# Retiming the cross-attention sample path: key and value cache loads, masked scores, softmax and value products over the memory-projection steps

A Trainium2 kernel in Tile, reviewed for correctness before it was run.

## The reference

~~~python
import math
import jax, jax.numpy as jnp
from jax import lax
import numpy as np
D_MODEL = 2048
BATCH = 1
SEQ = 256
DEPTH = 1
DEC_BATCH = 8
DEC_SEQ = 4
PAST_LEN = 2048
PAGE_SIZE = 128
N_BRANCH = 3
D_BR = D_MODEL // 2
D_A = D_BR
H_A = 4
DH_A = D_A // H_A
CHUNK = 128
D_CONV = D_BR
CONV_K = 31
D_POOL = D_BR
POOL_WINDOWS = (2, 4, 8, 16)
N_POOL = len(POOL_WINDOWS)
G_POOL = D_POOL // N_POOL
POOL_PAST = max(POOL_WINDOWS) - 1
MEM_LEN = 256
X_HEADS = 4
X_HEAD_DIM = D_MODEL // X_HEADS
D_FF = 4 * D_MODEL
D_IN = 2 * D_A + 2 * D_CONV + D_POOL + N_BRANCH * D_MODEL
SPLITS = (D_A, 2 * D_A, 2 * D_A + 2 * D_CONV, 2 * D_A + 2 * D_CONV + D_POOL)
RMS_EPS = 1e-6
LN_EPS = 1e-5
kernel_name = "gated_hybrid_chunkmlp_conv_pool_decoder_step"
def rms_norm(x, g):
    xf = x.astype(jnp.float32)
    y = xf * lax.rsqrt(jnp.mean(xf * xf, axis=-1, keepdims=True) + RMS_EPS)
    return (y * g.astype(jnp.float32)).astype(x.dtype)
def layer_norm(x, g, b):
    xf = x.astype(jnp.float32)
    mu = jnp.mean(xf, axis=-1, keepdims=True)
    xc = xf - mu
    var = jnp.mean(xc * xc, axis=-1, keepdims=True)
    y = xc * lax.rsqrt(var + LN_EPS) * g.astype(jnp.float32) + b.astype(jnp.float32)
    return y.astype(x.dtype)
def chunk_mixer(u, v, ln_g, ln_b, w_s, b_s):
    u = jax.nn.gelu(u)
    v = layer_norm(jax.nn.gelu(v), ln_g, ln_b)
    B, S, _ = v.shape
    L = min(S, CHUNK)
    vh = v.reshape(B, S // L, L, H_A, DH_A)
    w = jnp.tril(w_s[:, :L, :L]).astype(v.dtype)
    mixed = jnp.einsum('hts,bcshd->bcthd', w, vh)
    mixed = mixed + jnp.transpose(b_s[:, :L]).astype(v.dtype)[None, None, :, :, None]
    return u * mixed.reshape(B, S, D_A), v
def conv_module(c, past, conv_w, conv_b, ln_g, ln_b):
    a, gt = jnp.split(c, 2, axis=-1)
    glu = a * jax.nn.sigmoid(gt)
    full = jnp.concatenate([past.astype(glu.dtype), glu], axis=1)
    out = lax.conv_general_dilated(
        full, conv_w.astype(full.dtype)[:, None, :], window_strides=(1,), padding='VALID',
        dimension_numbers=('NWC', 'WIO', 'NWC'), feature_group_count=D_CONV)
    out = out + conv_b.astype(out.dtype)
    y = jax.nn.silu(layer_norm(out, ln_g, ln_b))
    return y, full[:, -(CONV_K - 1):]
def pool_mixer(p, past, pos0, pool_w, pool_scale):
    B, S, _ = p.shape
    P = POOL_PAST
    full = jnp.concatenate([past.astype(p.dtype), p], axis=1)
    cs = jnp.cumsum(full.astype(jnp.float32), axis=1)
    cs = jnp.pad(cs, ((0, 0), (1, 0), (0, 0)))
    end = cs[:, P + 1:P + 1 + S]
    pos = pos0 + jnp.arange(S)
    outs = []
    for gi, w in enumerate(POOL_WINDOWS):
        sl = slice(gi * G_POOL, (gi + 1) * G_POOL)
        start = cs[:, P + 1 - w:P + 1 - w + S, sl]
        cnt = jnp.minimum(w, pos + 1).astype(jnp.float32)[None, :, None]
        outs.append((end[..., sl] - start) / cnt)
    pooled = jnp.stack(outs, axis=2)
    mixed = (pooled - p.reshape(B, S, N_POOL, G_POOL).astype(jnp.float32)).astype(p.dtype)
    y = jnp.einsum('bsgc,gcd->bsgd', mixed, pool_w.astype(p.dtype)).reshape(B, S, D_POOL)
    return y * pool_scale.astype(y.dtype), full[:, -P:]
def mem_kv(mem, g_mem, w_k, w_v):
    B, M, _ = mem.shape
    m = rms_norm(mem, g_mem)
    k = (m @ w_k).reshape(B, M, X_HEADS, X_HEAD_DIM)
    v = (m @ w_v).reshape(B, M, X_HEADS, X_HEAD_DIM)
    return k, v
def cross_attn(h, k, v, w_q, w_o):
    B, S, _ = h.shape
    q = (h @ w_q).reshape(B, S, X_HEADS, X_HEAD_DIM)
    s = jnp.einsum('bqhd,bkhd->bhqk', q, k.astype(q.dtype)).astype(jnp.float32) * (X_HEAD_DIM ** -0.5)
    pr = jax.nn.softmax(s, axis=-1).astype(q.dtype)
    o = jnp.einsum('bhqk,bkhd->bqhd', pr, v.astype(q.dtype)).reshape(B, S, D_MODEL)
    return o @ w_o
def decoder_layer(x, mk, mv, conv_past, pool_past, pos0,
                  g_mix, w_in, ln_v_g, ln_v_b, w_s, b_s, conv_w, conv_b, ln_c_g, ln_c_b,
                  pool_w, pool_scale, w_branch, w_out, g_xattn, w_xq, w_xo, g_mlp, w_up, w_down):
    B, S, _ = x.shape
    h = rms_norm(x, g_mix)
    z = h @ w_in
    u, v, c, p, gate = jnp.split(z, SPLITS, axis=-1)
    y_a, v_state = chunk_mixer(u, v, ln_v_g, ln_v_b, w_s, b_s)
    y_b, conv_state = conv_module(c, conv_past, conv_w, conv_b, ln_c_g, ln_c_b)
    y_c, pool_state = pool_mixer(p, pool_past, pos0, pool_w, pool_scale)
    ys = jnp.stack([y_a, y_b, y_c], axis=2)
    br = jnp.einsum('bsnc,ncd->bsnd', ys, w_branch)
    gates = jax.nn.sigmoid(gate.reshape(B, S, N_BRANCH, D_MODEL))
    merged = jnp.sum(gates * br, axis=2)
    x = x + merged @ w_out
    x = x + cross_attn(rms_norm(x, g_xattn), mk, mv, w_xq, w_xo)
    hm = rms_norm(x, g_mlp)
    x = x + jnp.square(jax.nn.relu(hm @ w_up)) @ w_down
    return x, v_state, conv_state, pool_state
def setup_inputs(seed: int = 0) -> dict:
    key = jax.random.key(seed)
    ks = iter(jax.random.split(key, 40))
    def nrm(shape, scale):
        return jax.random.normal(next(ks), shape, jnp.float32) * scale
    def gain(shape):
        return 1.0 + nrm(shape, 0.05)
    return {
        "x_prompt": nrm((BATCH, SEQ, D_MODEL), 1.0),
        "x_sample": nrm((DEC_BATCH, DEC_SEQ, D_MODEL), 1.0),
        "mem_prompt": nrm((BATCH, MEM_LEN, D_MODEL), 1.0),
        "cache_mem_k": nrm((DEPTH, DEC_BATCH, MEM_LEN, X_HEADS, X_HEAD_DIM), 1.0),
        "cache_mem_v": nrm((DEPTH, DEC_BATCH, MEM_LEN, X_HEADS, X_HEAD_DIM), 1.0),
        "state_conv": nrm((DEPTH, DEC_BATCH, CONV_K - 1, D_CONV), 0.5),
        "state_pool": nrm((DEPTH, DEC_BATCH, POOL_PAST, D_POOL), 1.0),
        "g_mix": gain((DEPTH, D_MODEL)),
        "w_in": nrm((DEPTH, D_MODEL, D_IN), D_MODEL ** -0.5),
        "ln_v_g": gain((DEPTH, D_A)),
        "ln_v_b": nrm((DEPTH, D_A), 0.02),
        "w_s": nrm((DEPTH, H_A, CHUNK, CHUNK), CHUNK ** -0.5),
        "b_s": 1.0 + nrm((DEPTH, H_A, CHUNK), 0.1),
        "conv_w": nrm((DEPTH, CONV_K, D_CONV), CONV_K ** -0.5),
        "conv_b": nrm((DEPTH, D_CONV), 0.02),
        "ln_c_g": gain((DEPTH, D_CONV)),
        "ln_c_b": nrm((DEPTH, D_CONV), 0.02),
        "pool_w": nrm((DEPTH, N_POOL, G_POOL, G_POOL), G_POOL ** -0.5),
        "pool_scale": 1.0 + nrm((DEPTH, D_POOL), 0.1),
        "w_branch": nrm((DEPTH, N_BRANCH, D_BR, D_MODEL), D_BR ** -0.5),
        "w_out": nrm((DEPTH, D_MODEL, D_MODEL), D_MODEL ** -0.5),
        "g_xattn": gain((DEPTH, D_MODEL)),
        "g_mem": gain((DEPTH, D_MODEL)),
        "w_xq": nrm((DEPTH, D_MODEL, D_MODEL), D_MODEL ** -0.5),
        "w_xk": nrm((DEPTH, D_MODEL, D_MODEL), D_MODEL ** -0.5),
        "w_xv": nrm((DEPTH, D_MODEL, D_MODEL), D_MODEL ** -0.5),
        "w_xo": nrm((DEPTH, D_MODEL, D_MODEL), D_MODEL ** -0.5),
        "g_mlp": gain((DEPTH, D_MODEL)),
        "w_up": nrm((DEPTH, D_MODEL, D_FF), D_MODEL ** -0.5),
        "w_down": nrm((DEPTH, D_FF, D_MODEL), D_FF ** -0.5),
        "g_final": gain((D_MODEL,)),
    }
def reference(x_prompt, x_sample, mem_prompt, cache_mem_k, cache_mem_v, state_conv, state_pool,
              g_mix, w_in, ln_v_g, ln_v_b, w_s, b_s, conv_w, conv_b, ln_c_g, ln_c_b,
              pool_w, pool_scale, w_branch, w_out, g_xattn, g_mem, w_xq, w_xk, w_xv, w_xo,
              g_mlp, w_up, w_down, g_final):
    xp, xs = x_prompt, x_sample
    Bp = xp.shape[0]
    mk_p, mv_p, conv_p, pool_p = [], [], [], []
    conv_s, pool_s, chunk_s = [], [], []
    for l in range(DEPTH):
        lw = (g_mix[l], w_in[l], ln_v_g[l], ln_v_b[l], w_s[l], b_s[l], conv_w[l], conv_b[l],
              ln_c_g[l], ln_c_b[l], pool_w[l], pool_scale[l], w_branch[l], w_out[l],
              g_xattn[l], w_xq[l], w_xo[l], g_mlp[l], w_up[l], w_down[l])
        mk, mv = mem_kv(mem_prompt, g_mem[l], w_xk[l], w_xv[l])
        zc = jnp.zeros((Bp, CONV_K - 1, D_CONV), xp.dtype)
        zp = jnp.zeros((Bp, POOL_PAST, D_POOL), xp.dtype)
        xp, _, cp, pp = decoder_layer(xp, mk, mv, zc, zp, 0, *lw)
        mk_p.append(mk); mv_p.append(mv); conv_p.append(cp); pool_p.append(pp)
        xs, vs, cs, ps = decoder_layer(xs, cache_mem_k[l], cache_mem_v[l], state_conv[l],
                                       state_pool[l], PAST_LEN, *lw)
        conv_s.append(cs); pool_s.append(ps); chunk_s.append(vs)
    y_prompt = rms_norm(xp, g_final)
    y_sample = rms_norm(xs, g_final)
    new_mem_k_prompt = jnp.stack(mk_p)
    new_mem_v_prompt = jnp.stack(mv_p)
    new_conv_prompt = jnp.stack(conv_p)
    new_pool_prompt = jnp.stack(pool_p)
    new_conv_sample = jnp.stack(conv_s)
    new_pool_sample = jnp.stack(pool_s)
    new_chunk_v_sample = jnp.stack(chunk_s)
    return (y_prompt, y_sample, new_mem_k_prompt, new_mem_v_prompt, new_conv_prompt,
            new_pool_prompt, new_conv_sample, new_pool_sample, new_chunk_v_sample)
_drawn_inputs = setup_inputs
def setup_inputs(seed=0):
    import zlib
    import numpy as np
    out = dict(_drawn_inputs(seed))
    spreads = {}
    factors = {'ln_v_b': 2.923, 'conv_b': 4.705, 'ln_c_g': 3.214, 'ln_c_b': 8.0, 'g_xattn': 8.0}
    for name, (base, spread) in spreads.items():
        noise = np.random.default_rng([zlib.crc32(name.encode()), seed]).standard_normal(out[name].shape)
        drawn = base * np.exp(spread * noise) if base else spread * noise
        out[name] = __import__('jax').numpy.asarray(drawn.astype(out[name].dtype))
    for name, factor in factors.items():
        out[name] = (out[name] * factor).astype(out[name].dtype)
    return out
~~~

## The kernel before

This version passed the check below.

Parts that the change does not touch are left out, as marked.

~~~python
from contextlib import ExitStack
import concourse.bass as bass
import concourse.tile as tile
from concourse import mybir
from concourse.masks import make_identity
from concourse._compat import with_exitstack
F32 = mybir.dt.float32
F32R = mybir.dt.float32r
AF = mybir.ActivationFunctionType
ALU = mybir.AluOpType
AX = mybir.AxisListType
PSUM = bass.MemoryType.PSUM
DRAM = bass.MemoryType.DRAM
P = 128
DM = 2048
KT = DM // P
NP = 256
NS = 32
NT = NP + NS
NB = 8
DQ = 4
MEM = 256
CK = 31
PP = 15
WINDOWS = (2, 4, 8, 16)
RMS_EPS = 1e-6
LN_EPS = 1e-5
XSCALE = 512.0 ** -0.5
TOK = ((0, 128), (128, 128), (256, 32))
G_MIX, G_XATTN, G_MLP, G_FIN = 0, 16, 32, 48
CONV_B, LNC_G, LNC_B, POOL_S = 64, 72, 80, 88
# ... lines 32 to 41 left out
):
# ... lines 43 to 47 left out
    const = ctx.enter_context(tc.tile_pool(name="const", bufs=1))
    actp = ctx.enter_context(tc.tile_pool(name="actp", bufs=1))
    wpool = ctx.enter_context(tc.tile_pool(name="wpool", bufs=3))
    small = ctx.enter_context(tc.tile_pool(name="small", bufs=2))
    dram = ctx.enter_context(tc.tile_pool(name="dram", bufs=1, space=DRAM))
    x_scr = dram.tile([P, KT, NT], F32, name="x_scr")
    k_scr = dram.tile([MEM, DM], F32, name="k_scr")
    ps_pool = ctx.enter_context(tc.tile_pool(name="ps_pool", bufs=8, space=PSUM))
    def psum():
        t = ps_pool.tile([P, 512], F32, name="ps", tag="ps")
        return t
    ident = const.tile([P, P], F32, name="ident")
    make_identity(nc, ident)
    ones = const.tile([P, P], F32, name="ones")
    v_.memset(ones, 1.0)
    mhalf = const.tile([P, 3], F32, name="mhalf")
    v_.memset(mhalf, -0.5)
    r_mem = const.tile([P, 2], F32, name="r_mem")
    warm = const.tile([P, 3], F32, name="warm")
    s_.activation(warm, mhalf, AF.Copy, scale=1.0)
    gvec = const.tile([P, 96], F32, name="gvec")
    gmem = const.tile([P, 16], F32, name="gmem")
    gx = const.tile([P, 16], F32, name="gx")
    same = const.tile([P, 4, 32], F32, name="same")
# ... lines 72 to 74 left out
    def gcol(base, t):
        return gvec[:, base + t:base + t + 1]
    clock = [0, 0]
    pending = []
# ... lines 79 to 124 left out
    AHEAD = 2
    def load_w(c, pieces=1):
        w, k0, n0 = plan[c]
        raw = wpool.tile([P, 4, 512], F32, name="raw", tag="raw")
# ... lines 129 to 135 left out
    def split_w(i):
        raw = raws[i // 2]
        t0 = 2 * (i % 2)
        hi = wpool.tile([P, 2, 512], F32R, name="w_hi", tag="w_hi")
        lo = wpool.tile([P, 2, 512], F32R, name="w_lo", tag="w_lo")
        blocked = plan[i // 2][0] is w_xq
        n = 1 if i == 0 or blocked else 2
        for t in range(0, 2, n):
            dh, dl, src = hi[:, t:t + n], lo[:, t:t + n], raw[:, t0 + t:t0 + t + n]
# ... lines 145 to 158 left out
    def next_half(w, k0, n0):
# ... lines 160 to 162 left out
        advance(i)
        return halves.pop(i)
    def split_act(hi, lo, src):
        s_.copy(hi, src)
# ... lines 167 to 174 left out
    class Quarters:
# ... lines 176 to 178 left out
        def add(self):
            i = len(self.t)
            q_hi = actp.tile([P, 4, self.n], F32R, name=f"q_hi{i}", tag=f"q_hi{i}")
            q_lo = actp.tile([P, 4, self.n], F32R, name=f"q_lo{i}", tag=f"q_lo{i}")
            self.t.append((q_hi, q_lo))
        def hi(self, kt):
            return self.t[kt // 4][0][:, kt % 4, :]
        def lo(self, kt):
            return self.t[kt // 4][1][:, kt % 4, :]
    class Whole:
        def __init__(self, hi, lo):
            self.h, self.l = hi, lo
        def hi(self, kt):
            return self.h[:, kt, :]
        def lo(self, kt):
            return self.l[:, kt, :]
    def product(acc, act, hi, lo, kt, i, j, nkt):
        wh = hi[:, i, j * P:(j + 1) * P]
# ... lines 197 to 201 left out
    def proj(w, nkt, n0, act, evac, bg=0, w_k0=0, last=False):
        acc = [psum() for _ in range(4)]
        for kc in range(0, nkt, 4):
            if last and kc == nkt - 4:
# ... lines 206 to 210 left out
                tick()
                return
            for half in range(2):
                hi, lo = next_half(w, w_k0 + kc + 2 * half, n0)
# ... lines 215 to 239 left out
    def token_rstd(acc, n, eps):
# ... lines 241 to 243 left out
        ms = small.tile([P, 3], F32, name="ms")
        v_.tensor_scalar(ms[:, 0:2], st[:, 0:2], 1.0 / n, eps, ALU.mult, ALU.add)
        v_.tensor_scalar(ms[:32, 2:3], st[:32, 2:3], 1.0 / n, eps, ALU.mult, ALU.add)
        r = small.tile([P, 3], F32, name="r_tok")
        rpow(r[:, 0:2], ms[:, 0:2])
        rpow(r[:32, 2:3], ms[:32, 2:3])
        return r
    def token_diag(r):
        dg = small.tile([P, NT], F32, name="dg", tag="t288", bufs=4)
        for i, (t0, tn) in enumerate(TOK):
            v_.tensor_scalar(dg[:tn, t0:t0 + tn], ident[:tn, :tn], r[:tn, i:i + 1], None, ALU.mult)
        return dg
    def broadcast_tokens(dg):
        out = psum()
        for t0, tn in TOK:
            t_.matmul(out[:, t0:t0 + tn], ones[:tn, :], dg[:tn, t0:t0 + tn], start=True, stop=True)
        rb = small.tile([P, NT], F32, name="rb")
        v_.tensor_copy(rb, out[:, :NT])
        return rb
    def stats_later(acc, n, eps, box, start):
        def s1():
# ... lines 265 to 272 left out
    def t288(name):
        t = small.tile([P, NT], F32, name=name, tag="t288", bufs=4)
        return t
    def square_acc(acc, src, first):
        if first:
            s_.activation(acc, src, AF.Square)
        else:
            sq = t288("sq")
            s_.activation(sq, src, AF.Square)
            v_.tensor_tensor(acc, acc, sq, ALU.add)
    br = ExitStack()
    bp = br.enter_context(tc.tile_pool(name="branch", bufs=1))
    def sig(shape, name):
        t = bp.tile(shape, F32, name=name, tag="sig", bufs=5)
        return t
    gm_n = small.tile([16, P], F32, name="gm_n", tag="dgs")
    s_.dma_start(gm_n, g_mix[0].rearrange("(t p) -> t p", p=P))
    xs_ = x_sample.rearrange("b q d -> (b q) d")
    x_s = bp.tile([P, DM], F32, name="x_s", tag="u")
    x_p = []
    for cp in range(4):
# ... lines 294 to 298 left out
        if cp < 2:
            load_w(cp, 2 if cp == 0 else 1)
    vecn = bp.tile([96, P], F32, name="vecn", tag="tmpv")
    row = 0
    for vec in (g_mix, g_xattn, g_mlp, g_final, conv_b, ln_c_g, ln_c_b, pool_scale):
        src = vec[0] if len(vec.shape) == 2 else vec
        n = src.shape[0] // P
        g_.dma_start(vecn[row:row + n, :], src.rearrange("(t p) -> t p", p=P))
# ... lines 307 to 315 left out
    xT0 = [bp.tile([P, 8, NT], F32, name=f"xT0{i}", tag=("yh", "yl")[i]) for i in range(2)]
# ... lines 317 to 319 left out
    ss = small.tile([P, 3, 4], F32, name="ss")
    g_.memset(ss, 1.0)
    xbox = {}
    def x_of(kt):
        return xT0[kt // 8][:, kt % 8, :]
    def x_first(kt):
        pt = psum()
# ... lines 327 to 332 left out
    def x_squares(cp):
        for c in range(3):
            piece = x_p[cp][:, c, :] if c < 2 else x_s[:32, cp * 512:(cp + 1) * 512]
            rn = P if c < 2 else 32
            junk = small.tile([P, 512], F32, name="junk", tag="kn", bufs=3)
            s_.activation(junk[:rn], piece, AF.Square, accum_out=ss[:rn, c, cp:cp + 1])
    def x_rstd():
        ms = small.tile([P, 3], F32, name="ms")
        v_.reduce_sum(ms, ss, axis=AX.X)
        v_.tensor_scalar(ms, ms, 1.0 / DM, RMS_EPS, ALU.mult, ALU.add)
        r = small.tile([P, 3], F32, name="r_tok")
# ... lines 344 to 353 left out
    for i in range(7):
        for kt in (2 * i + 2, 2 * i + 3):
            later(max(0.5 * i, 1), lambda kt=kt: x_first(kt))
    for cp in range(4):
        later(2 + cp // 2, lambda cp=cp: x_squares(cp))
    later(4, x_rstd)
    later(5, lambda: xbox.update(rb=broadcast_tokens(xbox["dg"])))
    for kt in range(KT):
        later(6 + kt // 4 if kt < 8 else 8, lambda kt=kt: x_normed(kt))
    for i in range(2):
        later(9, lambda i=i: s_.dma_start(x_scr[:, 8 * i:8 * i + 8], xT0[i]))
    cwT = bp.tile([P, 8, CK], F32, name="cwT")
    glu = actp.tile([P, KT * NT], F32, name="glu", tag="xT")
    gp = glu[:, :8 * 286].rearrange("p (t n) -> p t n", t=8)
    gs = glu[:, 8 * 286:8 * 286 + 8 * 272].rearrange("p (t b n) -> p t b n", t=8, b=8)
    pf = bp.tile([P, KT * NT], F32, name="pf", tag="m")
# ... lines 370 to 402 left out
    wsn = bp.tile([P, 4, P], F32, name="wsn", tag="tmpv")
    wbd = bp.tile([32, 4, 32], F32, name="wbd")
    wT = bp.tile([P, 4, P], F32, name="wT")
    wTs = bp.tile([32, 4, 32], F32, name="wTs")
    bsB = bp.tile([P, 4, P], F32, name="bsB")
    invc = bp.tile([P, 4, 16], F32, name="invc")
# ... lines 409 to 412 left out
    def mixer_mask():
# ... lines 414 to 417 left out
        for gi, w in enumerate(WINDOWS):
            for t in range(w):
                dst = invc[:, gi, t:t + 1] if t < w - 1 else invc[:, gi, t:16]
                g_.memset(dst, 1.0 / (t + 1))
    def mixer_mask_small():
# ... lines 423 to 437 left out
    def smp(ap):
        return ap.rearrange("p (b q) -> p b q", q=DQ)
    cv = bp.tile([P, 8, NT], F32, name="cv", tag="cv")
    def tap(t, k):
        def go():
            o, i, wk = cv[:, t, :NP], gp[:, t, k:k + NP], cwT[:, t, k:k + 1]
            if k == 0:
                v_.tensor_scalar(o, i, wk, gcol(CONV_B, t), ALU.mult, ALU.add)
            else:
                v_.scalar_tensor_tensor(o, i, wk, o, ALU.mult, ALU.add)
        return go
    def taps_sample(t, hb):
        def go():
            win = gs[:, t, 4 * hb:4 * hb + 4, 0:DQ]
            win = bass.AP(tensor=win.tensor, offset=win.offset, ap=list(win.ap) + [[1, CK]])
            pr_ = small.tile([P, 16, CK], F32, name="pr_", tag="kn", bufs=3)
# ... lines 454 to 456 left out
            if hb == 1:
                v_.tensor_scalar(cv[:, t, NP:NT], cv[:, t, NP:NT], gcol(CONV_B, t), None, ALU.add)
        return go
    for half in range(2):
        def evac_a(j, acc, half=half):
            t = half * 4 + j
            if half == 0:
                rb = xbox["rb"]
                v_.tensor_tensor(gp[:, t, 30:286], acc[:, :NP], rb[:, :NP], ALU.mult)
                v_.tensor_tensor(gs[:, t, :, 30:34], smp(acc[:, NP:NT]), smp(rb[:, NP:NT]), ALU.mult)
                return
            s_.copy(gp[:, t, 30:286], acc[:, :NP])
            s_.copy(gs[:, t, :, 30:34], smp(acc[:, NP:NT]))
# ... lines 470 to 483 left out
    def rows_out(src, rows, put):
        def quarter(q4):
            rt = small.tile([32, 512], F32, name="rt", tag="kn", bufs=3)
# ... lines 487 to 493 left out
    def rows_out_sample(src, dst, r0):
        st = small.tile([P, 8, NS], F32, name="stg", tag="t288", bufs=4)
# ... lines 496 to 513 left out
    mix = bp.tile([P, 8, NT], F32, name="mix", tag="u")
    def pooled(t):
# ... lines 516 to 518 left out
        for lev in range(gi + 1):
# ... lines 520 to 522 left out
            nx = small.tile([P, PP + NP + NB * (PP + DQ)], F32, name="nx", tag="kn", bufs=3)
# ... lines 524 to 529 left out
        hd = small.tile([P, 16], F32, name="hd")
# ... lines 531 to 536 left out
    def new_y():
        y_hi = bp.tile([P, 8, NT], F32R, name="y_hi", tag="yh")
        y_lo = bp.tile([P, 8, NT], F32R, name="y_lo", tag="yl")
        return Whole(y_hi, y_lo)
    yc = new_y()
    pbox = {}
# ... lines 543 to 565 left out
    lnB = bp.tile([P, 2, 1024], F32, name="lnB", tag="m")
# ... lines 567 to 569 left out
    def v_normed(i):
# ... lines 571 to 573 left out
        st = small.tile([P, 2, 6], F32, name="bst")
# ... lines 575 to 580 left out
        mv = small.tile([P, 2], F32, name="mv")
        v_.bn_aggr(mv[:tn], st[:tn])
        ve = small.tile([P, 1], F32, name="ms1")
        v_.tensor_scalar(ve[:tn], mv[:tn, 1:2], LN_EPS, None, ALU.add)
        rs = small.tile([P, 1], F32, name="rs")
# ... lines 586 to 595 left out
    u = bp.tile([P, 8, NT], F32, name="u", tag="u")
# ... lines 597 to 608 left out
                         bsB[:, h:h + 1, :].to_broadcast([P, 2, P]), ALU.add)
        v_.tensor_tensor(smp(mx[:, NP:NT]), smp(pt[:, NP:NT]), bsB[:, h:h + 1, 0:DQ].to_broadcast([P, NB, DQ]), ALU.add)
        v_.tensor_tensor(u[:, t, :], u[:, t, :], mx, ALU.mult)
    for t in range(8):
        later(1 + t, lambda t=t: mixing(t))
    merged = bp.tile([P, KT, NT], F32, name="merged", tag="m")
    def gate(n, j):
        sg = sig([P, 4, NT], "sg")
        def evac_gate(i, acc):
            s_.activation(sg[:, i, :], acc, AF.Sigmoid)
        proj(w_in, KT, GATE0 + n * DM + j * 512, act, evac_gate, bg=2)
        return sg
    for j in range(4):
        sg = gate(2, j)
        def evac_c(i, acc, sg=sg, j=j):
            v_.tensor_tensor(merged[:, 4 * j + i, :], acc, sg[:, i, :], ALU.mult)
        proj(w_branch[2], 8, j * 512, yc, evac_c, bg=2)
    ya = new_y()
    for t in range(8):
        later(1 + t // 2, lambda t=t: split_act(ya.hi(t), ya.lo(t), u[:, t, :]))
    for j in range(4):
        sg = gate(0, j)
        def evac_b(i, acc, sg=sg, j=j):
            t = 4 * j + i
            gb = t288("gb")
            v_.tensor_tensor(gb, acc, sg[:, i, :], ALU.mult)
            v_.tensor_tensor(merged[:, t, :], merged[:, t, :], gb, ALU.add)
        proj(w_branch[0], 8, j * 512, ya, evac_b, bg=2)
    while background:
        background.pop(0)()
    cbox = {}
    cacc = small.tile([P, NT], F32, name="acc")
    cacc2 = small.tile([P, NT], F32, name="acc")
    def conv_sum():
        v_.tensor_tensor(cacc, cv[:, 0, :], cv[:, 1, :], ALU.add)
        for t in range(2, 8):
            v_.tensor_tensor(cacc, cacc, cv[:, t, :], ALU.add)
    def conv_mean():
        pm = psum()
        t_.matmul(pm[:, :NT], ones, cacc, start=True, stop=True)
        mb = t288("mb")
        v_.tensor_scalar(mb, pm[:, :NT], 1.0 / 1024, None, ALU.mult)
        cbox["mb"] = mb
    def conv_centre(t):
        v_.tensor_tensor(cv[:, t, :], cv[:, t, :], cbox["mb"], ALU.subtract)
        square_acc(cacc2, cv[:, t, :], t == 0)
    yb = new_y()
    def conv_out(t):
        tn_ = t288("tn_")
        v_.tensor_tensor(tn_, cv[:, t, :], cbox["rb"], ALU.mult)
        sg = t288("sgm")
        s_.activation(sg, tn_, AF.Sigmoid, bias=gcol(LNC_B, t), scale=gcol(LNC_G, t))
        v_.tensor_scalar(cv[:, t, :], tn_, gcol(LNC_G, t), gcol(LNC_B, t), ALU.mult, ALU.add)
        v_.tensor_tensor(cv[:, t, :], cv[:, t, :], sg, ALU.mult)
        split_act(yb.hi(t), yb.lo(t), cv[:, t, :])
    later(1, conv_sum)
    later(3, conv_mean)
    for t in range(8):
        later(4 + t // 4, lambda t=t: conv_centre(t))
        later(12 + t, lambda t=t: conv_out(t))
    stats_later(cacc2, 1024, LN_EPS, cbox, 7)
    sgs = [gate(1, j) for j in range(4)]
    xT = actp.tile([P, KT, NT], F32, name="xT", tag="xT")
    later(2, lambda: nc.sync.dma_start(xT, x_scr))
    act = Quarters()
    for j in range(4):
        act.add()
        def evac_m(i, acc, sg=sgs[j], j=j):
            t = 4 * j + i
            gb = t288("gb")
            v_.tensor_tensor(gb, acc, sg[:, i, :], ALU.mult)
            v_.tensor_tensor(merged[:, t, :], merged[:, t, :], gb, ALU.add)
            split_act(act.hi(t), act.lo(t), merged[:, t, :])
        proj(w_branch[1], 8, j * 512, yb, evac_m)
    flush()
    br.close()
    def residual(w, src, gain):
        acc = small.tile([P, NT], F32, name="acc")
        new, box = Quarters(), {}
        def operands(qr):
            new.add()
            for t in range(4 * qr, 4 * qr + 4):
                split_act_gain(new.hi(t), new.lo(t), xT[:, t, :], gcol(gain, t))
        for j in range(4):
            def evac(i, ps, j=j):
                t = 4 * j + i
                v_.tensor_tensor(xT[:, t, :], xT[:, t, :], ps, ALU.add)
                square_acc(acc, xT[:, t, :], t == 0)
            if j == 3:
                for qr in range(3):
                    later(2 * qr + 3, lambda qr=qr: operands(qr))
            proj(w, KT, j * 512, src, evac)
        operands(3)
        stats_later(acc, DM, RMS_EPS, box, 1)
        return new, box
    xa = ExitStack()
    xp = xa.enter_context(tc.tile_pool(name="xattn", bufs=1))
    q = xp.tile([P, KT, NT], F32, name="q")
    base = clock[0] + 64
    def at(step, fn):
        later(base + step - clock[0], fn)
    def ring_tile(name, shape, dtype=F32):
        t = xp.tile(shape, dtype, name=name, tag="ring", bufs=9)
        return t
    def kv_tile():
        kv = xp.tile([P, 1024], F32, name="kv", bufs=6)
        return kv
    kraw, kts = {}, {}
    def k_load(n):
        b, h = divmod(n, 4)
        kv = kv_tile()
        for qd in range(4):
            nc.sync.dma_start(
                kv[32 * qd:32 * qd + 32].rearrange("p (m r) -> p m r", r=P),
                cache_mem_k[0, b, :, h, qd * P:(qd + 1) * P].rearrange("(m p) r -> p m r", p=32))
        kraw[n] = kv
    def k_transposed(n):
        kT = ring_tile("kT", [P, 4, MEM])
        v_.transpose(kT.rearrange("p k (m c) -> p k m c", c=32),
                     kraw.pop(n).rearrange("p (m k r) -> p k m r", k=4, r=32))
        kts[n] = kT
    def q_masked(b):
        qm = xp.tile([P, KT, NS], F32, name="qm", bufs=2)
        g_.memset(qm, 0.0)
        g_.tensor_copy(qm[:, :, DQ * b:DQ * b + DQ], q[:, :, NP + DQ * b:NP + DQ * b + DQ])
        sbox["q", b] = qm
    def k_scores(b):
        qm = sbox.pop(("q", b))
        kT = [kts.pop(4 * b + h) for h in range(4)]
        for k in range(4):
            for h in range(4):
                t_.matmul(sbox["sc"][32 * h:32 * h + 32, :MEM], qm[:, 4 * h + k, :], kT[h][:, k, :],
                          start=b == 0 and k == 0, stop=b == NB - 1 and k == 3, tile_position=(0, 32 * h))
    sbox = {}
    def score_step(b):
        return 1 + 2.5 * b
    def value_step(b):
        return 24 + 5 * b
    def k_step(n):
        if n < 9:
            return 4 * n - 60
        return score_step((n - 9) // 4) + 0.5 + 0.3 * ((n - 9) % 4)
    for n in range(32):
        at(4 * n - 62 if n < 15 else k_step(n - 6) + 0.2, lambda n=n: k_load(n))
        at(k_step(n), lambda n=n: k_transposed(n))
    for b in range(NB):
        at(score_step(b) - 0.5, lambda b=b: q_masked(b))
        at(score_step(b), lambda b=b: k_scores(b))
    act, box = residual(w_out, act, G_XATTN)
    m1 = Quarters(MEM)
    mbox = {}
    mss = small.tile([P, 2, 4], F32, name="mss")
    def mem_load(qr):
        mraw = wpool.tile([P, 4, 512], F32, name="mraw", tag="raw")
        nc.sync.dma_start(mraw[:, :2], mem_prompt[0, :, qr * 512:(qr + 1) * 512].rearrange("(c p) n -> p c n", p=P))
        mbox[qr] = mraw
    def mem_transposed(qr):
        m1.add()
        mraw = mbox[qr]
        for c in range(2):
            junk = small.tile([P, 512], F32, name="junk", tag="kn", bufs=3)
            s_.activation(junk, mraw[:, c, :], AF.Square, accum_out=mss[:, c, qr:qr + 1])
        for k2 in range(0, 4, 2):
            pt = psum()
            for d in range(2):
                for c in range(2):
                    t_.transpose(pt[:, d * 256 + c * P:d * 256 + (c + 1) * P],
                                 mraw[:, c, (k2 + d) * P:(k2 + d + 1) * P], ident)
            for d in range(2):
                kt = 4 * qr + k2 + d
                split_act_gain(m1.hi(kt), m1.lo(kt), pt[:, d * 256:(d + 1) * 256], gmem[:, kt:kt + 1])
    def mem_rstd():
        ms = small.tile([P, 3], F32, name="ms")
        v_.reduce_sum(ms[:, :2], mss, axis=AX.X)
        v_.tensor_scalar(ms[:, :2], ms[:, :2], 1.0 / DM, RMS_EPS, ALU.mult, ALU.add)
        rpow(r_mem, ms[:, :2])
    def gmem_load():
        gn = small.tile([16, P], F32, name="gm_n", tag="dgs")
        s_.dma_start(gn, g_mem[0].rearrange("(t p) -> t p", p=P))
        mbox["g"] = gn
    def gmem_transposed():
        vt = psum()
        t_.transpose(vt[:, :16], mbox["g"], ident[:16, :16])
        v_.tensor_copy(gmem, vt[:, :16])
    later(1, gmem_load)
    later(4, gmem_transposed)
    for h in range(4):
        def evac_q(i, acc, h=h):
            v_.tensor_tensor(q[:, 4 * h + i, :], acc, box["rb"], ALU.mult)
        if h == 3:
            for qr in range(4):
                later(2 * qr + 1, lambda qr=qr: mem_load(qr))
            for qr in range(3):
                later(2 * qr + 3, lambda qr=qr: mem_transposed(qr))
        proj(w_xq, KT, h * 512, act, evac_q)
    mem_transposed(3)
    mem_rstd()
    assert clock[0] == base
    sbox["sc"] = psum()
    def softmax_rows(sc, out, rows):
        mx = small.tile([P, 1], F32, name="smax")
        v_.reduce_max(mx[:rows], sc, axis=AX.X)
        nm = small.tile([P, 1], F32, name="nmax")
        v_.tensor_scalar(nm[:rows], mx[:rows], -XSCALE, None, ALU.mult)
        sm = small.tile([P, 1], F32, name="ssum")
        s_.activation(out, sc, AF.Exp, bias=nm[:rows], scale=XSCALE, accum_out=sm[:rows])
        rc = small.tile([P, 1], F32, name="srec")
        v_.reciprocal(rc[:rows], sm[:rows])
        v_.tensor_scalar(out, out, rc[:rows], None, ALU.mult)
    def sample_softmax():
        psm = t288("psm")[:, :MEM]
        softmax_rows(sbox["sc"][:, :MEM], psm, P)
        sbox["psm"] = psm
    def sample_probs():
        psm = sbox["psm"]
        pt = psum()
        for c in range(2):
            t_.transpose(pt[:, c * P:(c + 1) * P], psm[:, c * P:(c + 1) * P], ident)
        psT = xp.tile([P, 2, 4, NS], F32, name="psT")
        s_.copy(psT, pt[:, :MEM].rearrange("p (c h s) -> p c h s", c=2, h=4))
        osc = psum()
        sbox["psT"], sbox["osc"] = psT, osc
    def probs_masked(b):
        pTm = xp.tile([P, 2, 4, NS], F32, name="pTm", bufs=2)
        g_.memset(pTm, 0.0)
        bs = slice(DQ * b, DQ * b + DQ)
        g_.tensor_copy(pTm[:, :, :, bs], sbox["psT"][:, :, :, bs])
        sbox["p", b] = pTm
    vraw = {}
    def v_load(n):
        b, c, hp = n // 4, n // 2 % 2, n % 2
        kv = kv_tile()
        nc.sync.dma_start(kv.rearrange("p (h d) -> p h d", h=2),
                          cache_mem_v[0, b, c * P:(c + 1) * P, 2 * hp:2 * hp + 2])
        vraw[n] = kv
    def sample_values(b):
        pTm = sbox.pop(("p", b))
        for c in range(2):
            for h in range(4):
                t_.matmul(sbox["osc"][32 * h:32 * h + 32, :], pTm[:, c, h, :],
                          vraw[4 * b + 2 * c + h // 2][:, (h % 2) * 512:(h % 2 + 1) * 512],
                          start=b == 0 and c == 0, stop=b == NB - 1 and c == 1, tile_position=(0, 32 * h))
    def sample_out():
        os_sb = small.tile([P, 512], F32, name="os_sb", tag="kn", bufs=3)
        s_.copy(os_sb, sbox["osc"])
        sbox["os"] = os_sb
    def sample_out2():
        pt = psum()
        for d in range(4):
            t_.transpose(pt[:, d * P:(d + 1) * P], sbox["os"][:, d * P:(d + 1) * P], ident)
        for d in range(4):
            v_.tensor_copy(q.rearrange("p (h d) n -> p d h n", d=4)[:, d, :, NP:NT],
                           pt[:, d * P:(d + 1) * P].rearrange("p (h s) -> p h s", h=4))
    hb = {}
    def head_load(h):
        kn = wpool.tile([P, 4, 512], F32, name="knat", tag="raw")
        for qd in range(4):
            nc.sync.dma_start(kn[32 * qd:32 * qd + 32, :2].rearrange("p t (m r) -> p (t m) r", r=P),
                              k_scr[:, h * 512 + qd * P:h * 512 + (qd + 1) * P].rearrange("(m p) r -> p m r", p=32))
        k_hi = ring_tile("k_hi", [P, 4, MEM], F32R)
        k_lo = ring_tile("k_lo", [P, 4, MEM], F32R)
        q_hi = ring_tile("q_hi", [P, 4, NP], F32R)
        q_lo = ring_tile("q_lo", [P, 4, NP], F32R)
        pr = small.tile([P, 2, MEM], F32, name="pr", tag="kn", bufs=3)
        hb.update(kn=kn, k=(k_hi, k_lo), q=(q_hi, q_lo), pr=pr)
    def head_keys(h, k2):
        kn, (k_hi, k_lo), (q_hi, q_lo) = hb["kn"], hb["k"], hb["q"]
        kn2 = small.tile([P, 2, MEM], F32, name="kn2", tag="kn", bufs=3)
        v_.transpose(kn2.rearrange("p k (m c) -> p k m c", c=32),
                     kn[:, :2].rearrange("p t (m k r) -> p k (t m) r", k=4, r=32)[:, k2:k2 + 2])
        split_act(k_hi[:, k2:k2 + 2, :], k_lo[:, k2:k2 + 2, :], kn2)
        split_act(q_hi[:, k2:k2 + 2, :], q_lo[:, k2:k2 + 2, :], q[:, 4 * h + k2:4 * h + k2 + 2, :NP])
    def head_scores(i):
        (k_hi, k_lo), (q_hi, q_lo) = hb["k"], hb["q"]
        sc = psum()
        ts = slice(i * P, (i + 1) * P)
        for k in range(4):
            t_.matmul(sc[:, :MEM], q_hi[:, k, ts], k_hi[:, k, :], start=k == 0, stop=False)
            t_.matmul(sc[:, :MEM], q_hi[:, k, ts], k_lo[:, k, :], start=False, stop=False)
            t_.matmul(sc[:, :MEM], q_lo[:, k, ts], k_hi[:, k, :], start=False, stop=k == 3)
        softmax_rows(sc[:, :MEM], hb["pr"][:, i, :], P)
    def head_probs():
        pr = hb["pr"]
        pt = psum()
        for c in range(2):
            for i in range(2):
                t_.transpose(pt[:, c * 256 + i * P:c * 256 + (i + 1) * P], pr[:, i, c * P:(c + 1) * P], ident)
        p_hl = ring_tile("p_hl", [P, 2, 2, NP], F32R)
        p_hi, p_lo = p_hl[:, 0], p_hl[:, 1]
        split_act(p_hi, p_lo, pt.rearrange("p (c t) -> p c t", c=2))
        hb["p"] = (p_hi, p_lo)
    def head_values(h, d, vv, pv):
        (v_hi, v_lo), (p_hi, p_lo) = vv, pv
        po = psum()
        ds_ = slice(d * P, (d + 1) * P)
        for c in range(2):
            t_.matmul(po[:, :NP], v_hi[:, c, ds_], p_hi[:, c, :], start=c == 0, stop=False)
            t_.matmul(po[:, :NP], v_hi[:, c, ds_], p_lo[:, c, :], start=False, stop=False)
            t_.matmul(po[:, :NP], v_lo[:, c, ds_], p_hi[:, c, :], start=False, stop=c == 1)
        s_.copy(q[:, 4 * h + d, :NP], po[:, :NP])
    at(20, sample_softmax)
    at(21, sample_probs)
    for b in range(NB):
        at(value_step(b) - 0.5, lambda b=b: probs_masked(b))
        at(value_step(b), lambda b=b: sample_values(b))
    for n in range(32):
        at(k_step(26 + n) + 0.2 if n < 6 else value_step((n - 6) // 4) + 0.5 + (n - 6) % 4, lambda n=n: v_load(n))
    at(60, sample_out)
    at(60.5, sample_out2)
    act = Quarters()
    def attended(qr):
        act.add()
        for t in range(4 * qr, 4 * qr + 4):
            split_act(act.hi(t), act.lo(t), q[:, t, :])
    for qr in range(3):
        later(63 + 0.5 * qr, lambda qr=qr: attended(qr))
    for h in range(4):
        def evac_k(c, acc, h=h):
            kn = small.tile([P, 512], F32, name="kn", bufs=3)
            v_.tensor_scalar(kn, acc, r_mem[:, c:c + 1], None, ALU.mult)
            def put():
                s_.dma_start(k_scr[c * P:(c + 1) * P, h * 512:(h + 1) * 512], kn)
                s_.dma_start(new_mem_k[0, 0, c * P:(c + 1) * P, h, :], kn)
            later(1, put)
        proj_mem(w_xk, h * 512, m1, evac_k)
    for h in range(4):
        later(1, lambda h=h: head_load(h))
        later(3, lambda h=h: head_keys(h, 0))
        later(3, lambda h=h: head_keys(h, 2))
        later(4, lambda: head_scores(0))
        later(5, lambda: head_scores(1))
        later(7, head_probs)
        v_hi = ring_tile("v_hi", [P, 2, 512], F32R)
        v_lo = ring_tile("v_lo", [P, 2, 512], F32R)
        def evac_v2(c, acc, h=h, v_hi=v_hi, v_lo=v_lo):
            vv = small.tile([P, 512], F32, name="vv", tag="kn", bufs=3)
            v_.tensor_scalar(vv, acc, r_mem[:, c:c + 1], None, ALU.mult)
            split_act(v_hi[:, c, :], v_lo[:, c, :], vv)
            later(1, lambda: s_.dma_start(new_mem_v[0, 0, c * P:(c + 1) * P, h, :], vv))
        proj_mem(w_xv, h * 512, m1, evac_v2)
        for d in range(4):
            later(2 if h == 3 else 1, lambda h=h, d=d, vv=(v_hi, v_lo), pv=hb["p"]: head_values(h, d, vv, pv))
    later(3, lambda: attended(3))
    later(4, xa.close)
    act, box = residual(w_xo, act, G_MLP)
    mlp = ExitStack()
    mp = mlp.enter_context(tc.tile_pool(name="mlp", bufs=1))
    facc = small.tile([P, NT], F32, name="acc")
    class Hidden(Quarters):
        def add(self):
            h_hi = mp.tile([P, 4, NT], F32R, name="h_hi", bufs=8)
            h_lo = mp.tile([P, 4, NT], F32R, name="h_lo", bufs=8)
            self.t.append((h_hi, h_lo))
    for qt in range(4):
        hid = Hidden()
        for j in range(4):
            hid.add()
            def evac_up(i, acc, j=j, hid=hid):
                t = 4 * j + i
                z = t288("z")
                v_.tensor_tensor(z, acc, box["rb"], ALU.mult)
                h2 = t288("h2")
                v_.scalar_tensor_tensor(h2, z, 0.0, z, ALU.max, ALU.mult)
                split_act(hid.hi(t), hid.lo(t), h2)
            proj(w_up, KT, qt * DM + j * 512, act, evac_up)
        if qt < 3:
            for j in range(4):
                def evac_down(i, acc, j=j):
                    t = 4 * j + i
                    v_.tensor_tensor(xT[:, t, :], xT[:, t, :], acc, ALU.add)
                proj(w_down, KT, j * 512, hid, evac_down, w_k0=qt * KT)
    sqs = []
    y = {}
    for i, tags in enumerate((("h_hi", "h_hi"), ("h_lo", "h_lo"), ("h_hi", "h_lo"))):
        for half, tag in enumerate(tags):
            yt = mp.tile([P, 1024], F32, name=f"y{i}{half}", tag=tag, bufs=8)
            y[i, half] = yt
    def final(t, acc):
        v_.tensor_tensor(xT[:, t, :], xT[:, t, :], acc, ALU.add)
        if t < 14:
            square_acc(facc, xT[:, t, :], t == 0)
        else:
            sq = t288("sql")
            s_.activation(sq, xT[:, t, :], AF.Square)
            sqs.append(sq)
        if t < 15:
            v_.tensor_scalar(xT[:, t, :], xT[:, t, :], gcol(G_FIN, t), None, ALU.mult)
        else:
            s_.activation(xT[:, t, :], xT[:, t, :], AF.Copy, scale=gcol(G_FIN, t))
    def rows(j, i):
        t0, tn = TOK[i]
        pt = psum()
        for k in range(4):
            t_.transpose(pt[:tn, k * P:(k + 1) * P], xT[:, 4 * j + k, t0:t0 + tn], ident)
        return pt
    def rows_keep(j, i):
        tn = TOK[i][1]
        s_.copy(y[i, j // 2][:tn, (j % 2) * 512:(j % 2 + 1) * 512], rows(j, i)[:tn, :])
    for j in range(4):
        proj(w_down, KT, j * 512, hid, lambda i, acc, j=j: final(4 * j + i, acc), w_k0=3 * KT, last=j == 3)
        if j < 3:
            for i in range(3):
                later(2 + i, lambda j=j, i=i: rows_keep(j, i))
    ms = small.tile([P, 3], F32, name="msf")
    g_.memset(ms, 1.0)
    sts = [psum() for _ in TOK]
    parts = [facc] + sqs
    for n, part in enumerate(parts):
        for st, (t0, tn) in zip(sts, TOK):
            t_.matmul(st[:tn, 0:1], part[:, t0:t0 + tn], ones[:, 0:1], start=n == 0, stop=n == len(parts) - 1)
    for i, (st, (t0, tn)) in enumerate(zip(sts, TOK)):
        v_.tensor_scalar(ms[:tn, i:i + 1], st[:tn, 0:1], 1.0 / DM, RMS_EPS, ALU.mult, ALU.add)
    r = small.tile([P, 3], F32, name="rf")
    rpow(r, ms)
    pts = [rows(3, i) for i in range(3)]
    for i, (t0, tn) in enumerate(TOK):
        rt = r[:tn, i:i + 1]
        dst = y_sample.rearrange("b q d -> (b q) d") if i == 2 else y_prompt[0, t0:t0 + tn, :]
        w = 512 if i == 0 else 1024
        for o in range(0, 1024, w):
            v_.tensor_scalar(y[i, 0][:tn, o:o + w], y[i, 0][:tn, o:o + w], rt, None, ALU.mult)
            nc.sync.dma_start(dst[:, o:o + w], y[i, 0][:tn, o:o + w])
        s_.activation(y[i, 1][:tn, 512:], pts[i][:tn, :], AF.Copy, scale=rt)
        s_.activation(y[i, 1][:tn, :512], y[i, 1][:tn, :512], AF.Copy, scale=rt)
        nc.sync.dma_start(dst[:, 1024:], y[i, 1][:tn])
    mlp.close()
_INS = ['x_prompt', 'x_sample', 'mem_prompt', 'cache_mem_k', 'cache_mem_v', 'state_conv', 'state_pool',
        'g_mix', 'w_in', 'ln_v_g', 'ln_v_b', 'w_s', 'b_s', 'conv_w', 'conv_b', 'ln_c_g', 'ln_c_b',
        'pool_w', 'pool_scale', 'w_branch', 'w_out', 'g_xattn', 'g_mem', 'w_xq', 'w_xk', 'w_xv', 'w_xo',
        'g_mlp', 'w_up', 'w_down', 'g_final']
_OUTS = [(1, 256, 2048), (8, 4, 2048), (1, 1, 256, 4, 512), (1, 1, 256, 4, 512), (1, 1, 30, 1024),
         (1, 1, 15, 1024), (1, 8, 30, 1024), (1, 8, 15, 1024), (1, 8, 4, 1024)]
def kernel(**inputs):
    import numpy as _np
    import concourse.bacc as _bacc
    import concourse.tile as _tile
    from concourse import mybir as _mybir
    from concourse.bass_utils import run_bass_kernel_spmd as _run
    nc = _bacc.Bacc("TRN2", target_bir_lowering=False, num_devices=1)
    arrays, args = {}, []
    for name in _INS:
        a = _np.ascontiguousarray(inputs[name])
        arrays[f"in_{name}_dram"] = a
        args.append(nc.dram_tensor(f"in_{name}_dram", a.shape, _mybir.dt.from_np(a.dtype), kind="ExternalInput").ap())
    for i, shape in enumerate(_OUTS):
        args.append(nc.dram_tensor(f"out_{i}_dram", shape, _mybir.dt.float32, kind="ExternalOutput").ap())
    with _tile.TileContext(nc) as tc:
        decoder_step_kernel(tc, *args)
    r = _run(nc, [arrays], core_ids=[0])
    return tuple(r.results[0][f"out_{i}_dram"] for i in range(len(_OUTS)))
~~~

## The change

The change spreads the cached-key loads, key transposes and sample score products over the whole `w_xk` projection. It moves the sample softmax to the start of the `w_xv` projection and packs the value products into the steps that follow. Key loads 15..31 run at a steady rate of one per 1.65 steps, and each transpose comes at least two steps after its load. The aim is to even out DMA traffic against the weight stream without changing any arithmetic.

~~~diff
--- before.py
+++ after.py
@@ -740,17 +740,19 @@
                 t_.matmul(sbox["sc"][32 * h:32 * h + 32, :MEM], qm[:, 4 * h + k, :], kT[h][:, k, :],
                           start=b == 0 and k == 0, stop=b == NB - 1 and k == 3, tile_position=(0, 32 * h))
     sbox = {}
     def score_step(b):
-        return 1 + 2.5 * b
+        return 0.5 + 2.5 * b if b < 4 else 12 + 6.5 * (b - 4)
     def value_step(b):
-        return 24 + 5 * b
+        return 34.5 + 3.6 * b
+    def k_load_step(n):
+        return 4 * n - 62 if n < 15 else 1 + 1.65 * (n - 15)
     def k_step(n):
         if n < 9:
             return 4 * n - 60
-        return score_step((n - 9) // 4) + 0.5 + 0.3 * ((n - 9) % 4)
+        return max(score_step((n - 9) // 4) + 0.5 + 0.3 * ((n - 9) % 4), k_load_step(n) + 2)
     for n in range(32):
-        at(4 * n - 62 if n < 15 else k_step(n - 6) + 0.2, lambda n=n: k_load(n))
+        at(k_load_step(n), lambda n=n: k_load(n))
         at(k_step(n), lambda n=n: k_transposed(n))
     for b in range(NB):
         at(score_step(b) - 0.5, lambda b=b: q_masked(b))
         at(score_step(b), lambda b=b: k_scores(b))
@@ -905,17 +907,17 @@
             t_.matmul(po[:, :NP], v_hi[:, c, ds_], p_hi[:, c, :], start=c == 0, stop=False)
             t_.matmul(po[:, :NP], v_hi[:, c, ds_], p_lo[:, c, :], start=False, stop=False)
             t_.matmul(po[:, :NP], v_lo[:, c, ds_], p_hi[:, c, :], start=False, stop=c == 1)
         s_.copy(q[:, 4 * h + d, :NP], po[:, :NP])
-    at(20, sample_softmax)
-    at(21, sample_probs)
+    at(32.5, sample_softmax)
+    at(33.5, sample_probs)
     for b in range(NB):
         at(value_step(b) - 0.5, lambda b=b: probs_masked(b))
         at(value_step(b), lambda b=b: sample_values(b))
     for n in range(32):
-        at(k_step(26 + n) + 0.2 if n < 6 else value_step((n - 6) // 4) + 0.5 + (n - 6) % 4, lambda n=n: v_load(n))
-    at(60, sample_out)
-    at(60.5, sample_out2)
+        at(28.5 + 0.8 * n if n < 6 else value_step((n - 6) // 4) + 0.3 + 0.8 * ((n - 6) % 4), lambda n=n: v_load(n))
+    at(61, sample_out)
+    at(61.5, sample_out2)
     act = Quarters()
     def attended(qr):
         act.add()
         for t in range(4 * qr, 4 * qr + 4):
~~~

## The check

The check is the build for the chip, then a run in the instruction-level simulator with its race detector on. The run must end, and the outputs must be finite and agree with the reference within bounds. The ways it can end:

A. it passes
B. a data race: two accesses to the same memory (SBUF, PSUM or DRAM) that nothing orders, a PSUM bank conflict among them
C. a semaphore race: a wait that different increments can meet, or an increment or clear that is not ordered with a wait and can change what the wait sees
D. deadlock or hang: instructions wait on each other for ever, whether the build finds the cycle, the simulator stops, or the run times out
E. NaN or inf turns up in an output or on the way
F. wrong values: finite, but they differ from the reference by more than the check allows
G. a read of memory that was never written or still holds another tile's data, or an access out of bounds
H. the build refuses the kernel: no space, an operand or instruction that the hardware rules do not allow, or a check of the builder such as low-precision accumulation
I. the chip stops the program with an error

## The review, before the run

Only the times of deferred closures change. What can break is therefore program order: a read placed before its write, a dictionary entry popped too early, or a slot requested before its holder is finished.

**Key loads before transposes.** Loads 15..31 run at 1, 2.65, ... 27.4. `k_step` is at least `k_load_step(n) + 2`, so `kraw.pop(n)` always finds its entry.

**Transposes before scores.** Scores run at 0.5, 3, 5.5, 8, 12, 18.5, 25 and 31.5. The last tile each needs (3, 7, 11, 15, 19, 23, 27, 31) is written at -48, -32, 1.6, 4.1, 9.6, 16.2, 22.8 and 29.4. Safe.

**Ring of 9.** `kT` n takes over from n-9.
- n=9 at 1.0 follows scores 0 at 0.5, and n=17 at 6.3 follows scores 2 at 5.5.
- n=21 at 12.9 follows scores 3 at 8, n=25 at 19.5 follows scores 4 at 12, and n=29 at 26.1 follows scores 5 at 18.5.
- The head tiles are first written at about 35, after scores 7 at 31.5. No cycle.

**`kv`, 6 slots.** Load n needs transpose n-6.
- Load 15 and transpose 9 both fall at exactly 1.0. Transpose 9 is registered first, and even the other order only makes the DMA wait.
- Load 31 at 27.4 follows transpose 25 at 19.5.
- Value loads 0..5 run at 28.5..32.5, after transposes 26..31 at 21.15..29.4.
- Later value loads follow `sample_values((n-6)//4)` by at least 0.3.
- `sample_values(7)` at 59.7 follows load 31 at 57.2.

**Softmax chain.** Scores 7 at 31.5, softmax 32.5, `sample_probs` 33.5, `probs_masked(0)` 34.0, values 34.5. `sample_out` at 61 follows 59.7, and `sample_out2` at 61.5 precedes `attended(0)` at 63. Ordered.

**PSUM.** `sc` now lives until 32.5 and `osc` begins about then. The old version held `osc` for about 39 steps across many allocations, so the 8 banks act as a free pool. The `start` flags stay per 32-partition quadrant and are unchanged.

**`kn`, 3 slots.** `pr` (60..63) and `os_sb` (61..62) overlap. The `vv` tiles come afterwards. Fits.

**Least trusted: `q_masked(0)`.** `at(score_step(b) - 0.5, ...)` gave 0.5 for b=0 before and gives exactly 0.0 now. The due time is therefore `base`.

`assert clock[0] == base` stands after the last `proj(w_xq, ...)`. The tick that brings the clock to `base` is thus the final tick inside that projection, not the first one of `w_xk`. The old 0.5 could not fire until the clock had passed `base`, by which time the whole projection had returned.

`q_masked(0)` copies `q[:, :, NP:NP + 4]` over all 16 tiles. Up to that point, tiles 12..15 are written only by `evac_q` for h=3. If `proj` evacuates after its loop of halves, the final tick runs the copy before those writes. No dependency can then exist from a later write to an earlier read.

The order of evacuation and tick lies in the omitted body of `proj`. Visible hints point to evacuation after the tick:
- `operands(3)` and `mem_transposed(3)` are called directly after `proj` instead of at step 8.
- `later(1, put)` inside `evac_k` delays the store by a real step only if the last tick has already passed.
- The `last` branch needs an explicit `return`.

None of this is proof. If evacuation sits inside the final half before `tick()`, the change is clean.

If the fault is real, `q` occupies space from the closed `branch` pool, so the copy reads bytes that still belong to an earlier tile or were never written. `k_scores(0)` itself is fine: 0.5 fires after `sbox["sc"] = psum()`.

**Numerics, shapes, dtypes.** Unchanged.

Chances: A 0.40, B 0.02, C 0.01, D 0.06, E 0.05, F 0.02, G 0.40, H 0.03, I 0.01. The boundary tick on the changed line tips the balance.

Forecast: G

## The result

The version read memory that it had not written, or went out of bounds.

~~~text
RuntimeError: Attempt to read data for sbuf tensor q_8299 (id: 827) accessed memory that's potentially conflicting with
  - sg_6932 (line 286, id: 682)
~~~

## The repair

A later version passed the same check. Against the failing version:

~~~diff
--- before.py
+++ after.py
@@ -735,19 +735,19 @@
     def k_scores(b):
         qm = sbox.pop(("q", b))
         kT = [kts.pop(4 * b + h) for h in range(4)]
         for k in range(4):
             for h in range(4):
                 t_.matmul(sbox["sc"][32 * h:32 * h + 32, :MEM], qm[:, 4 * h + k, :], kT[h][:, k, :],
                           start=b == 0 and k == 0, stop=b == NB - 1 and k == 3, tile_position=(0, 32 * h))
     sbox = {}
     def score_step(b):
-        return 0.5 + 2.5 * b if b < 4 else 12 + 6.5 * (b - 4)
+        return 1 + 2.5 * b if b < 4 else 12 + 6.5 * (b - 4)
     def value_step(b):
         return 34.5 + 3.6 * b
     def k_load_step(n):
         return 4 * n - 62 if n < 15 else 1 + 1.65 * (n - 15)
     def k_step(n):
         if n < 9:
             return 4 * n - 60
         return max(score_step((n - 9) // 4) + 0.5 + 0.3 * ((n - 9) % 4), k_load_step(n) + 2)
     for n in range(32):
~~~

## Why

**The fault.** The copy that builds sample 0's masked queries is due one instant too early. The changed line is `return 0.5 + 2.5 * b if b < 4 else 12 + 6.5 * (b - 4)`. `q_masked` is registered with `at(score_step(b) - 0.5, lambda b=b: q_masked(b))`. For b = 0 the step is 0.5 - 0.5 = 0.0, so the closure falls due exactly when the clock equals `base`. In the version before, `score_step(0)` was 1 and the step was 0.5.

**When the clock reaches `base`.** `base = clock[0] + 64` is set before `residual(w_out, ...)`.
- A `proj` over `KT` = 16 has four values of `kc` and two halves each. That is eight ticks if each half ticks once, although that line is omitted.
- Four `proj` calls in `residual` and four for `w_xq` make 64.
- `assert clock[0] == base`, placed after the last `proj(w_xq, ...)`, confirms the total.

The clock therefore reaches `base` inside the h = 3 call, not after it.

**The message.** `q_masked(0)` copies `q[:, :, NP + DQ * b:NP + DQ * b + DQ]`, which takes all 16 tiles of `q`. Up to that point the only writer of tiles 12..15 is `evac_q` with h = 3, through `q[:, 4 * h + i, :]`; `sample_out2` and `head_values` write them much later. With the copy running in the last tick, before those evacuations, it reads bytes that `q` had not written.

The tool says that a read of `q_8299` touched bytes conflicting with `sg_6932 (line 286, id: 682)`. Counting back from the marker "lines 294 to 298 left out", line 286 is `t = bp.tile(shape, F32, name=name, tag="sig", bufs=5)`. That is the helper `sig` of the `branch` pool, which the printed `gate` calls with the name "sg". `br.close()` freed the pool and `q` was placed over it. No dependency could help, because the read stood before its write in program order.

**The repair.** One line changes: `return 1 + 2.5 * b if b < 4 else ...`. It returns `q_masked(0)` to step 0.5, which cannot come due until a tick after `base`. By then the h = 3 `proj` has returned, so the write precedes the read in program order and is tracked. This is a cure and does not merely silence the check. It still leans on half a step, with no guard on `q`.

The same line also delays scores 0..3, `q_masked(1)` to `q_masked(3)` and some key transposes by up to half a step. For example, transpose 9 goes from 1.0 to 1.5. None of that is needed to put the read of `q` after its writes. `k_load_step`, the `max(...)` in `k_step`, `value_step`, the softmax times and the value loads stay as in the failing version. The later version passed with them, so they are not the cause.

**Not settled.** The bodies of `tick`, `later` and the end of `proj` are omitted. The message does not name the reading instruction or the tiles of `q` it hit. How many of tiles 12..15 were unwritten is therefore inferred.

## On a chip

The fault would do harm on a chip: the copy would take old bytes, `sg` data among them, in place of the unwritten queries, and head 3 of sample 0 would get wrong scores that flow into `y_sample`, with nothing in the code to raise an error. This rests on the code, where `qm[:, 4 * h + k, :]` feeds the score products; no chip run is shown.

## The review in hindsight

The review was right, and the deciding step was this: "`at(score_step(b) - 0.5, ...)` gave 0.5 for b=0 before and gives exactly 0.0 now. The due time is therefore `base`." It paired that with the position of the assert and with the tiles that, up to then, only the h = 3 projection writes. It also foresaw the form of the failure, bytes of the closed `branch` pool.

One supporting hint was weak. `mem_transposed(3)` after `proj` says nothing about evacuation order, because it reads `mbox` and not `q`. Continuing the pattern `2 * qr + 3` would put it at step 9, beyond the eight ticks, and not at "step 8". The doubt that left A and G level came from the omitted end of `proj` and was fair.

## What to carry to other kernels

When work is scheduled by a step counter, evaluate each changed time formula at its first index and compare the result with the boundary where its inputs become complete. A due time equal to the boundary may fire inside the producing call, before its last writes. Automatic dependency tracking follows the order in which code is issued, so a read issued before its write gets no protection from it.
